# A change to a kernel

A Trainium2 kernel in raw Bass. Each change is traced through the code before it is run; then its result is given, and at the end why.

## The inputs

From the reference program:

~~~python
D_MODEL = 1024
BATCH = 1
SEQ = 512
DEPTH = 1
N_META = 16
EPS = 1e-6
POOL_WINDOWS = (2, 4, 8, 16)
N_POOL_GROUPS = 4
D_POOL = D_MODEL // 2
POOL_GROUP = D_POOL // N_POOL_GROUPS
N_HEADS = 8
D_LAT = D_MODEL // 8
N_IDX_HEADS = 8
D_IDX = 32
INDEX_SCALE = (N_IDX_HEADS ** -0.5) * (D_IDX ** -0.5)
ATTN_SCALE = D_LAT ** -0.5
Q_BLOCK = 128
TOP_K_MAX = 256
D_CONV = D_MODEL // 2
CONV_WIDTH = 3
N_BRANCH = 3
D_FF = -(-8 * D_MODEL // (3 * 256)) * 256
SPLITS = (D_POOL, N_HEADS * D_LAT, D_LAT, N_IDX_HEADS * D_IDX, D_IDX,
          N_IDX_HEADS, D_CONV, D_CONV, D_CONV, N_BRANCH * D_MODEL)
N_IN = sum(SPLITS)
PLE_DIM = 256
HEAD_DIM = 64
FOX_HEADS = 8
SB_HEADS = 8
FOX_WIDTH = FOX_HEADS * HEAD_DIM
SB_WIDTH = SB_HEADS * HEAD_DIM
D_FF_2 = 2816
FORGET_BIAS_INIT = 2.0
IN_SIZES = (FOX_WIDTH, FOX_WIDTH, FOX_WIDTH, FOX_HEADS, SB_WIDTH, SB_WIDTH, SB_WIDTH, D_MODEL, D_MODEL)
IN_WIDTH = 3 * FOX_WIDTH + FOX_HEADS + 3 * SB_WIDTH + 2 * D_MODEL
def setup_inputs(seed=0):
    out = dict(first_inputs(seed))
    for name, value in second_inputs(seed + 1).items():
        if name != "x":
            out[name + "_2"] = value
    return out
def setup_inputs(seed=0):
    import zlib
    import numpy as np
    out = dict(_drawn_inputs(seed))
    spreads = {}
    factors = {'b_gate': 8.0,
     'kv_norm_g': 3.856,
     'ffn1_norm_2': 2.801,
     'forget_bias_2': 45.992,
     'q_norm_2': 8.0,
     'k_norm_2': 8.0,
     'ffn2_norm_2': 3.363,
     'ple_norm_2': 54.576}
    for name, (base, spread) in spreads.items():
        noise = np.random.default_rng([zlib.crc32(name.encode()), seed]).standard_normal(out[name].shape)
        drawn = base * np.exp(spread * noise) if base else spread * noise
        out[name] = __import__('jax').numpy.asarray(drawn.astype(out[name].dtype))
    for name, factor in factors.items():
        out[name] = (out[name] * factor).astype(out[name].dtype)
    return out
~~~

## The kernel

This version passes the check below. Parts that the changes do not touch are left out, as marked.

~~~python
from contextlib import ExitStack
import concourse.bass as bass
from concourse import mybir
F32 = mybir.dt.float32
F32R = mybir.dt.float32r
ACT = mybir.ActivationFunctionType
ALU = mybir.AluOpType
AX = mybir.AxisListType
P = 128
D = 1024
DK = D // P
T = 512
META = 16
TM = T + META
HALF = TM // 2
ROW = 576
QB = T // P
CH = 2048
CW = CH // DK
EPS = 1e-6
HEADS = 8
D_LAT = 128
ATTN_SCALE = D_LAT ** -0.5
D_IDX = 32
INDEX_SCALE = HEADS ** -0.5 * D_IDX ** -0.5
TOP_K = T // 4
D_FF = 2816
FK = D_FF // P
HEAD_DIM = 64
DOWN_K = (8, 8, 6)
NEG = -1.0e30
UNITS = 4
TAKEN = -3.0e38
O_U, O_Q, O_C, O_QI, O_KI, O_CB, O_CC, O_CU, O_G = 0, 512, 1536, 1664, 1920, 1960, 2472, 2984, 3496
KW = D_IDX + HEADS
S_FQ, S_FK, S_FV, S_FL, S_SQ, S_SK, S_SV, S_GF, S_GS = 0, 512, 1024, 1536, 1544, 2056, 2568, 3080, 4104
C_LAT, C_QI, C_Q, C_U, C_CC, C_CU, C_CB, C_AC, C_GB, C_WB, C_O = 0, 1, 2, 6, 8, 10, 12, 14, 26, 30, 34
C_F = (38, 72, 135)
C_D = (60, 94, 157)
C_FQ, C_FK, C_FL, C_FV, C_SQ, C_SK, C_SV, C_GF, C_GS, C_MX, C_O2 = 106, 108, 110, 111, 113, 115, 117, 119, 123, 127, 131
C_PG, C_PP, N_CHUNKS = 169, 173, 174
V_N1, V_N2, V_FIN, V_F1, V_MX, V_F2, V_PL, V_BG, V_PS, V_CW, V_KV, V_QN, V_KN, V_ROWS, V_FP = (
    0, 8, 16, 24, 32, 40, 48, 56, 80, 84, 96, 97, 98, 99, 99)
STEPS, _n = [], 0
for _third in range(84):
    _k = 1 if _third < 40 or _third % 3 != 1 and _third < 82 else 0
    STEPS.append(range(_n, _n + _k))
    _n += _k
PAIRED = 2 * HEADS
SCORED = PAIRED * QB
DSA_STEPS = {6 + n * 54 // (QB * HEADS + QB - 1): n for n in range(QB * HEADS + QB)}
SCORES = [(q, h, k0, min(k0 + w, META + P * (q + 1)))
          for q in range(QB) for w in [META + P * (q + 1) if q < QB - 1 else HALF]
          for h in range(HEADS) for k0 in range(0, META + P * (q + 1), w)]
SCORE_LEAD = 4
# ... lines 56 to 61 stand in the diff
    return t[:, n, :] if isinstance(n, int) else t[:, bass.ds(n, 1), :].rearrange("p o t -> p (o t)")
def col(t, n):
    return t[:, n:n + 1] if isinstance(n, int) else t[:, bass.ds(n, 1)]
def build(nc, I, out):
    with ExitStack() as ctx:
        def sb(name, shape, dt=F32):
            return ctx.enter_context(nc.sbuf_tensor(name, shape, dt))
        def sem(name):
            return ctx.enter_context(nc.semaphore(name))
        hT = sb("hT", [P, DK, TM])
        vec = sb("vec", [P, V_ROWS + DK])
        xh = sb("xh", [P, DK, ROW], F32R)
        xl = sb("xl", [P, DK, ROW], F32R)
        eps = sb("eps", [P, 1])
        m8 = sb("m8", [P, 8])
        raw = sb("raw", [P, 2, CH])
        whi = sb("whi", [P, 2, CH], F32R)
        wlo = sb("wlo", [P, 2, CH], F32R)
        rs = sb("rs", [P, TM])
        rt = sb("rt", [P, TM])
        sq = sb("sq", [P, TM])
        ssum_start = (nc.sbuf_base + 31) // 32 * 32
        ssum = sb("ssum", [P, TM])
        ident = sb("ident", [P, P])
        identr = sb("identr", [P, P], F32R)
        ones = sb("ones", [P, P])
        causalr = sb("causalr", [P, P], F32R)
        strictr = sb("strictr", [P, P], F32R)
        first_start = (nc.sbuf_base + 31) // 32 * 32
        onesblk = sb("onesblk", [P, P])
        causal = sb("causal", [P, P])
        strict = sb("strict", [P, P])
        wi = sb("wi", [P, QB, HEADS])
        rest = sb("rest", [P, 3 * HEADS * QB])
        nmx = sb("nmx", [P, QB * HEADS])
        den = sb("den", [P, QB * HEADS])
        rden = sb("rden", [P, QB * HEADS])
        rtok = sb("rtok", [P, QB])
        fbias = sb("fbias", [8, 1])
        arena_cols = 27648
        lead = (128 - (nc.sbuf_base + 31) // 32 * 32) % 256 // 4
        if lead:
            sb("pad", [P, lead])
        start = (nc.sbuf_base + 31) // 32 * 32
        arena = sb("arena", [P, arena_cols])
        def at(name, off, shape, dt=F32):
            n = 1
            for s in shape[1:]:
                n *= s
            assert off + n <= arena_cols, name
            return nc.alloc_sbuf_tensor_at(name, shape, dt, offset=start + 4 * off)
# ... lines 113 to 116 left out
        cT = at("cT", 0, [P, TM])
        ctok = at("ctok", 528, [P, QB + 1, P])
# ... lines 119 to 122 left out
        al = at("al", 9472, [P, 4, T], F32R)
        coh = at("coh", 11520, [P, 4, T], F32R)
        col_ = at("col_", 13568, [P, 4, T], F32R)
        cl = at("cl", 15616, [P, TM])
        kw = at("kw", 16144, [KW, TM])
        qst = at("qst", 7424, [3 * D_IDX, HEADS, T], F32R)
        kst = at("kst", 11520, [3 * D_IDX, TM], F32R)
        qih = at("qih", 12048, [P, 2, T], F32R)
        qiT = at("qiT", 17200, [P, 2, T])
        rc = at("rc", 19280, [P, TM])
        u = at("u", 19808, [P, 4, TM])
        pooled = at("pooled", 15616, [P, 4, T])
        win = at("win", 17664, [P, 2, TM])
        cc = at("cc", 18720, [P, 4, TM])
        cv = [at("cv0", 20832, [P, TM])[:], at("cv1", 24432, [P, TM])[:]]
        cy = at("cy", 21360, [P, 4, T])
        pwt = at("pwt", 23408, [P, 4, P])
        co = at("co", 23920, [P, T])
        msum = at("msum", 15616, [P, DK, T])
        atl = at("atl", 7424, [P, HEADS, T], F32R)
        pT = at("pT", 11520, [P, QB + 1, T])
        lm = at("lm", 14080, [P, 2, TM])
        pr = at("pr", 23808, [P, 2, TM])
        gb = at("gb", 19712, [P, DK, T])
        mh = at("mh", 11520, [P, DK, T], F32R)
        ml = at("ml", 15616, [P, DK, T], F32R)
        qF = at("qF", 0, [P, 4, T])
        kF = at("kF", 2048, [P, 4, T])
        qS = at("qS", 4096, [P, 4, T])
        kS = at("kS", 6144, [P, 4, T])
        yfh = at("yfh", 0, [P, 4, T], F32R)
        yfl = at("yfl", 2048, [P, 4, T], F32R)
        ysh = at("ysh", 4096, [P, 4, T], F32R)
        ysl = at("ysl", 6144, [P, 4, T], F32R)
        vF = at("vF", 8192, [P, QB, HEADS, P], F32R)
        qt1 = [at(f"qt1{z}", 12288 + 2048 * z, [P, T], F32R) for z in range(2)]
        qt2 = [at(f"qt2{z}", 12800 + 2048 * z, [P, T], F32R) for z in range(2)]
        kt1 = [at(f"kt1{z}", 13312 + 2048 * z, [P, T], F32R) for z in range(2)]
        kt2 = [at(f"kt2{z}", 13824 + 2048 * z, [P, T], F32R) for z in range(2)]
        vS = [at("vS0", 12288, [P, QB, 4, P], F32R), at("vS1", 16384, [P, QB, 4, P], F32R)]
        qs = at("qs", 18432, [P, 4, T])
        fpTh = at("fpTh", 18432, [P, QB, T], F32R)
        fpTl = at("fpTl", 20480, [P, QB, T], F32R)
        rtq = at("rtq", 22528, [P, 4, T])
        pu = at("pu", 22528, [P, UNITS, T])
        sel = at("sel", 24576, [P, HEADS, P])
        rest_of = at("rest_of", 24576, [P, 2, T])
        fz = at("fz", 25600, [8, T])
        ft = at("ft", 26112, [8, T])
        fF = at("fF", 26624, [8, T])
        fFs = at("fFs", 27136, [8, T], F32R)
        sq1 = [at(f"sq1{z}", 25600 + 1536 * z, [P, T], F32R) for z in range(2)]
        sk1 = [at("sk10", 26112, [P, T], F32R), nc.alloc_sbuf_tensor_at("sk11", [P, T], F32R, offset=first_start)]
        sk2 = [at("sk20", 26624, [P, T], F32R), nc.alloc_sbuf_tensor_at("sk21", [P, T], F32R, offset=ssum_start)]
        ysum, yhalf = rt[:, 0:T], sq[:, 0:T]
        gates = at("gates", 8192, [P, 2 * DK, T])
        m2h = at("m2h", 16384, [P, DK, T], F32R)
        m2l = at("m2l", 20480, [P, DK, T], F32R)
        sg = at("sg", 0, [P, DK, T])
        pTh = at("pTh", 4096, [P, 2, T], F32R)
        pTl = at("pTl", 5120, [P, 2, T], F32R)
        ptT = at("ptT", 7168, [P, 2, T])
        ps = ctx.enter_context(nc.psum_tensor("ps", [P, 8, 512], F32))
        raw_in = [sem("raw_in0"), sem("raw_in1")]
        raw_taken = sem("raw_taken")
        w_hi = sem("w_hi")
        w_lo = sem("w_lo")
        hi_part, lo_part = sem("hi_part"), sem("lo_part")
        tile_done = sem("tile_done")
        acc_free = sem("acc_free")
        consts, ones_done = sem("consts"), sem("ones_done")
        x_in = [sem(f"x_in{n}") for n in range(DK)]
        lat_in, lat_hi, lat_lo = [sem("lat_in0"), sem("lat_in1")], sem("lat_hi"), sem("lat_lo")
        vec_in, misc_in = sem("vec_in"), sem("misc_in")
        hq_ln = sem("hq_ln")
        sq_done, ssum_done, xh_done, x_split = sem("sq_done"), sem("ssum_done"), sem("xh_done"), sem("x_split")
        ss_done, rt_done, rs_done = sem("ss_done"), sem("rt_done"), sem("rs_done")
        dve_seq = sem("dve_seq")
        act_seq = sem("act_seq")
        ks_hi, ks_lo, qi_hi, qst_hi, qst_lo, wi_turned, wi_done = (
            sem("ks_hi"), sem("ks_lo"), sem("qi_hi"), sem("qst_hi"), sem("qst_lo"), sem("wi_turned"), sem("wi_done"))
        sc_zero = sem("sc_zero")
        ks_dup, qst_dup = sem("ks_dup"), sem("qst_dup")
        s_ready, relu_done, score_acc = sem("s_ready"), sem("relu_done"), sem("score_acc")
        csq_done, css_done, crt_done, c_done, c_turned, ctok_done = (
            sem("csq_done"), sem("css_done"), sem("crt_done"), sem("c_done"), sem("c_turned"), sem("ctok_done"))
        pooled_done, mix_done, ah_done, a_split = sem("pooled_done"), sem("mix_done"), sem("ah_done"), sem("a_split")
        co_done, coh_done, co_split = sem("co_done"), sem("coh_done"), sem("co_split")
        sig_done, mul_done, m_done, mh_done, m_split = (
            sem("sig_done"), sem("mul_done"), sem("m_done"), sem("mh_done"), sem("m_split"))
        silu_done, h_done, h_hi, h_split = sem("silu_done"), sem("h_done"), sem("h_hi"), sem("h_split")
        xn_done, gain_done = sem("xn_done"), sem("gain_done")
        sq2_done, ssum2_done, ms2_done, rt2_done = sem("sq2_done"), sem("ssum2_done"), sem("ms2_done"), sem("rt2_done")
        att = {k: {n: sem(f"{k}_{n}") for n in (
            "lg_ready", "mx_done", "lg_read", "exp_done", "p_ready", "pt_ready", "pt_copy_a", "pt_copy_d", "pv_ready", "hi_done",
            "y_split", "st_hi", "st_lo", "st_dup0", "st_dup1", "o_half", "y_sum")} for k in ("dsa", "fox", "sb")}
        hq_done, hq_ss, hq_rt, hq_out = sem("hq_done"), sem("hq_ss"), sem("hq_rt"), sem("hq_out")
        rtok_turned, rtok_done = sem("rtok_turned"), sem("rtok_done")
        fz_done, ft_done, f_done, f_hi, f_rows, f_lo = (
            sem("fz_done"), sem("ft_done"), sem("f_done"), sem("f_hi"), sem("f_rows"), sem("f_lo"))
        v_hi, st_zero = sem("v_hi"), sem("st_zero")
        p_in, ph_done, p_split = sem("p_in"), sem("ph_done"), sem("p_split")
        o_done, o_out = sem("o_done"), sem("o_out")
        def bank(c, t):
            return 2 * t if isinstance(c, int) and (C_GB <= c < C_WB or C_SQ <= c < C_MX) else 4 * (c % 2) + 2 * t
        def n_cols(c):
            if c == C_LAT:
                return DK * (P + KW)
            if c == C_FL:
                return DK * HEADS
            for d in C_D:
                if d <= c < d + 12 and (c - d) % 3 == 2:
                    return DOWN_K[2] * CW
            return CH
        def raw_level(c, per, i):
            return lin(32 * (c // 2 + c % 2), 16 * per, i)
        def score_bank(n):
            return 2 * (n % 4) + 1
        def turn_bank(n):
            return 5 - n % 2
        def out_bank(h):
            return 7 - h % 2
        def values_of(h):
            return vF[:, :, h, :] if h < HEADS else vS[(h - HEADS) // 4][:, :, h % 4, :]
        def outputs_of(i):
            return (yfh[:, i, :], yfl[:, i, :]) if i < 4 else (ysh[:, i - 4, :], ysl[:, i - 4, :])
        def near(h):
            return slice(HEAD_DIM * (h % 2), HEAD_DIM * (h % 2) + HEAD_DIM)
        def far(h):
            return slice(HEAD_DIM * (1 - h % 2), HEAD_DIM * (1 - h % 2) + HEAD_DIM)
        def part_rows(part):
            return (0, 3, 6, DK)[part], (0, 3, 6, DK)[part + 1]
        def stacked_at(n):
            return (n + 6) // QB if n % QB == 2 and n + 6 < SCORED else None
        kin = "(k p) n -> p k n"
        w1 = I["w_in"][0].rearrange(kin, p=P)
# ... lines 259 to 261 left out
        def _(sp):
            def slot(c, k, w):
                return raw[:, c % 2, 0:k * w].rearrange("p (k n) -> p k n", k=k)
            def load(c, parts, per=0, i=None):
# ... lines 266 to 268 left out
                for dst, src in parts:
                    sp.dma_start(dst, src).then_inc(raw_in[c % 2], 16)
# ... lines 271 to 392 left out
        def _(pool):
            pool.memset(ident[:], 0.0).then_inc(consts, 1)
# ... lines 395 to 399 left out
            pool.affine_select(out=ident[:], in_=ident[:], compare_op=ALU.not_equal, fill=1.0, base=0, **tri).then_inc(consts, 1)
# ... lines 401 to 405 left out
            def low(c, per=0, i=None):
                n = n_cols(c) // 4
                pool.wait_ge(w_hi, lin(c + 1, per, i))
                for part in range(4):
                    cs = slice(n * part, n * part + n)
                    ins = pool.tensor_tensor(wlo[:, c % 2, cs], raw[:, c % 2, cs], whi[:, c % 2, cs].bitcast(F32), ALU.subtract)
# ... lines 412 to 435 left out
            for z, first in enumerate((0, 32, 64, 96)):
                pool.wait_ge(consts, 12 + z)
                pool.affine_select(out=sel[:], in_=sel[:], compare_op=ALU.not_equal, fill=1.0, base=-first,
# ... lines 439 to 449 left out
            def low_of_part(c, part):
# ... lines 451 to 456 left out
                for z in range(2):
                    cs = slice(CW * k0 + half * z, CW * k0 + half * z + half)
                    ins = pool.tensor_tensor(wlo[:, c % 2, cs], raw[:, c % 2, cs], whi[:, c % 2, cs].bitcast(F32), ALU.subtract)
# ... lines 460 to 496 left out
        def _(pe):
            def passes(o, s, w_of, xhi, xlo, first, last):
                pe.matmul(o, w_of(whi), xhi, start=first, stop=False)
# ... lines 500 to 504 left out
            def chunk(c, hi, lo, per=0, i=None, X=None, full=(False, False), widths=(P, P), between=None, steps=None, ready=None):
# ... lines 506 to 510 left out
                for t in range(2):
# ... lines 512 to 516 left out
                    for k in range(DK):
# ... lines 518 to 524 left out
                        if full[t]:
                            for z in range(2):
                                cs = slice(HALF * z, HALF * z + HALF)
                                mm = passes(ps[0:m, b + z, 0:HALF], s, w_of, hi[:, k, cs], lo[:, k, cs], k == 0, k == DK - 1)
                        else:
                            cs = slice(0, T) if hi.shape[2] == T else slice(META, TM)
                            mm = passes(ps[0:m, b, :], s, w_of, hi[:, k, cs], lo[:, k, cs], k == 0, k == DK - 1)
                        if k == DK - 1:
                            mm.then_inc(tile_done, 1)
# ... lines 534 to 538 left out
            def norm_sums(S, c):
                pe.wait_ge(ssum_done, 9 * (S + 1))
                if S == 0:
                    for z in range(2):
                        mm = pe.matmul(ps[:, 5 + 2 * z, 0:HALF], ones[:], ssum[:, HALF * z:HALF * z + HALF], start=True, stop=True)
                else:
                    mm = pe.matmul(ps[:, bank(c + 1, 0) + 1, :], ones[:], ssum[:, META:TM], start=True, stop=True)
                if S == 2:
                    pe.wait_ge(ssum2_done, 9)
                    mm = pe.matmul(ps[:, bank(c + 1, 1) + 1, :], ones[:], ssum2, start=True, stop=True)
                mm.then_inc(ss_done, 1)
            def pair(c, hi_a, lo_a, hi_b, lo_b, per, i, second_ready=None):
                s = c % 2
                pe.wait_ge(w_lo, lin(c + 1, per, i))
                for t in range(2):
                    pe.wait_ge(acc_free, lin(2 * (c - 2) + t + 1, 2 * per, i))
                    for z, (h, l) in enumerate(((hi_a, lo_a), (hi_b, lo_b))):
                        if z and second_ready is not None:
                            pe.wait_ge(att["fox"]["y_split"], second_ready)
                        for k in range(4):
                            o = CW * (4 * z + k) + P * t
                            mm = passes(ps[:, bank(c, t) + z, :], s, lambda wt: wt[:, s, o:o + P],
                                        h[:, k, :], l[:, k, :], k == 0, k == 3)
                    mm.then_inc(tile_done, 1)
            def ffn(f, S, X):
# ... lines 564 to 567 left out
                    for j in range(2):
                        chunk(c + 2 + j, xh, xl, 2, i)
                c = C_D[f]
                with pe.Fori(0, 2) as i:
                    for j in range(2):
                        for r, kn in enumerate(DOWN_K):
                            cr, k0 = c + 3 * j + r, sum(DOWN_K[:r])
                            pe.wait_ge(w_lo, lin(cr + 1, 6, i))
                            if j == 0:
                                pe.wait_ge(h_split, FK * f + k0 + kn)
                            for t in range(2):
                                if r == 0:
                                    pe.wait_ge(acc_free, lin(2 * (c - 2 + j) + t + 1, 4 * j + 2 * t + 6, i))
                                for k in range(kn):
                                    o = CW * k + P * t
                                    mm = passes(ps[:, bank(c + j, t), :], cr % 2, lambda wt: wt[:, cr % 2, o:o + P],
                                                fh[:, k0 + k, :], fl[:, k0 + k, :], r == 0 and k == 0, r == 2 and k == kn - 1)
                                mm.then_inc(tile_done, 1)
            pe.wait_ge(consts, 9)
            chunk(C_LAT, xh, xl, X=0, full=(True, True), widths=(P, KW))
            chunk(C_QI, xh, xl, steps=lambda t, k: norm_sums(0, C_QI) if (t, k) == (0, 5) else None)
            def latent_sums():
                pe.wait_ge(csq_done, 1)
                for z in range(2):
                    mm = pe.matmul(ps[:, 5 + 2 * z, 0:HALF], ones[:], sq[:, HALF * z:HALF * z + HALF], start=True, stop=True)
                mm.then_inc(css_done, 1)
                for q in range(QB):
                    mm = pe.transpose(ps[:, 1, HEADS * q:HEADS * q + HEADS], kw[D_IDX:KW, META + P * q:META + P * q + P],
                                      ident[D_IDX:KW, D_IDX:KW])
                mm.then_inc(wi_turned, 1)
            chunk(C_Q, xh, xl, between=latent_sums)
            def score(n):
                q, h, k0, k1 = SCORES[n]
                if n >= 4:
                    pe.wait_ge(score_acc, n - 3)
                pe.matmul(ps[:, score_bank(n), 0:k1 - k0], qst[:, h, P * q:P * q + P], kst[:, k0:k1],
                          start=True, stop=True).then_inc(s_ready, 1)
            for j in range(3):
                def run(t, k):
                    n = DK * (2 * j + t) + k - SCORE_LEAD
                    if n == 0:
                        pe.wait_ge(qst_dup, 16)
                        pe.wait_ge(qst_lo, 4)
                        pe.wait_ge(ks_dup, 16)
                        pe.wait_ge(ks_lo, 1)
                        pe.wait_ge(wi_done, 1)
                        pe.wait_ge(crt_done, 1)
                    if 0 <= n < len(SCORES):
                        score(n)
                chunk(C_Q + 1 + j, xh, xl, steps=run)
            def turn_latents():
# ... lines 619 to 626 stand in the diff
            for c in range(C_U + 1, C_CB):
                chunk(c, xh, xl, full=(True, True))
            chunk(C_CB, xh, xl)
            def mix_pools():
                pe.wait_ge(misc_in, 32)
                pe.wait_ge(acc_free, 2 * C_CB)
                for g in range(4):
                    pe.wait_ge(pooled_done, g + 1)
                    pe.matmul(ps[:, 2 * g + 1, :], pwt[:, g, :], pooled[:, g, :], start=True, stop=True).then_inc(mix_done, 1)
            chunk(C_CB + 1, xh, xl, between=mix_pools)
            with pe.Fori(0, 2) as i:
                for q in range(2):
                    c = C_AC + 3 * q
                    chunk(c, xh, xl, 6, i)
                    chunk(c + 1, xh, xl, 6, i)
                    if q == 0:
                        pe.wait_ge(a_split, 4)
                        pe.wait_ge(co_split, 4)
                    pair(c + 2, ah, al, coh, col_, 6, i)
            def attention(A, read, scores, key_tiles, value_piece, bank_left, extra=0):
                def qk(n):
                    if n >= 2:
                        pe.wait_ge(A[read], n - 1)
                    scores(n).then_inc(A["lg_ready"], 1)
                def step(n):
                    if n + 2 < QB * HEADS:
                        qk(n + 2)
# ... lines 654 to 661 stand in the diff
                        value_piece(h - 1, q).then_inc(A["pv_ready"], 1)
                    if n < QB * HEADS:
                        pe.wait_ge(A["p_ready"], n + 1)
                        key_tiles(n, q).then_inc(A["pt_ready"], 1)
                return qk, step
            A = att["dsa"]
            def dsa_scores(n):
                h, q = divmod(n, QB)
                w = META + P * (q + 1)
                b = 1 + 2 * (n % 2)
                mm = pe.matmul(ps[:, b, 0:min(w, 512)], qT[:, h, P * q:P * q + P], cT[:, 0:min(w, 512)], start=True, stop=True)
                if w > 512:
                    mm = pe.matmul(ps[:, b + 1, 0:w - 512], qT[:, h, P * q:P * q + P], cT[:, 512:w], start=True, stop=True)
                return mm
# ... lines 676 to 688 stand in the diff
            qk, step = attention(A, "mx_done", dsa_scores, dsa_turn, dsa_piece, dsa_split, extra=1)
            pe.wait_ge(acc_free, 2 * (C_GB - 1))
            qk(0)
            qk(1)
            for j in range(4):
                def run(t, k):
                    n = DSA_STEPS.get(2 * DK * j + DK * t + k)
                    if n == 0:
                        pe.wait_ge(acc_free, 2 * C_GB)
                    if n is not None:
                        step(n)
                chunk(C_GB + j, xh, xl, steps=run)
            pe.wait_ge(acc_free, 2 * C_WB)
            with pe.Fori(0, 2) as i:
                for j in range(2):
                    chunk(C_WB + j, ath, atl, 2, i, ready=(att["dsa"]["y_split"], 0))
            with pe.Fori(0, 2) as i:
                for j in range(2):
                    chunk(C_O + j, mh, ml, 2, i, ready=(m_split, 0))
            ffn(0, 1, 1)
            ffn(1, 2, 2)
            chunk(C_FQ, xh, xl, X=3, between=lambda: norm_sums(3, C_FQ))
            def head_sums(n):
                pe.wait_ge(hq_done, n + 1)
                if n >= 2:
                    pe.wait_ge(hq_rt, n - 1)
                pe.matmul(ps[:, 5 + 2 * (n % 2), :], onesblk[:], rtq[:, n % 4, :], start=True, stop=True).then_inc(hq_ss, 1)
            chunk(C_FQ + 1, xh, xl)
            pe.wait_ge(rs_done, 4)
            for q in range(QB):
                mm = pe.transpose(ps[:, 1, P * q:P * q + P], rs[:, META + P * q:META + P * q + P], ident[:])
            mm.then_inc(rtok_turned, 1)
            head_sums(0)
            head_sums(1)
            for n, c in ((2, C_FK), (4, C_FK + 1)):
                chunk(c, xh, xl)
                head_sums(n)
                head_sums(n + 1)
            def tokens(c, steps=None):
                s = c % 2
                pe.wait_ge(w_lo, c + 1)
                for t in range(2):
                    pe.wait_ge(acc_free, 2 * (c - (1 if c >= C_SQ else 2)) + t + 1)
                    for z in range(2):
                        q = 2 * t + z
                        o = ps[:, bank(c, t), CW * z:CW * z + CW]
                        for k in range(DK):
                            th, tl = (x[:, k, META + P * q:META + P * q + P] for x in (xh, xl))
                            ch, clo = (wt[:, s, CW * k:CW * k + CW] for wt in (whi, wlo))
                            pe.matmul(o, th, ch, start=k == 0, stop=False)
                            pe.matmul(o, th, clo, start=False, stop=False)
                            mm = pe.matmul(o, tl, ch, start=False, stop=k == DK - 1)
                            if z and k == DK - 1:
                                mm.then_inc(tile_done, 1)
# ... lines 743 to 746 left out
            for k in range(DK):
                mm = passes(ps[0:HEADS, bank(C_FL, 0), :], 0, lambda wt: wt[:, C_FL % 2, HEADS * k:HEADS * k + HEADS],
                            xh[:, k, META:TM], xl[:, k, META:TM], k == 0, k == DK - 1)
            mm.then_inc(tile_done, 2)
# ... lines 751 to 783 left out
            def value_piece(h, j):
                o, v = ps[:, out_bank(h), P * j:T], values_of(h)
                if j == 0:
                    pe.wait_ge(F["pt_copy_a"], QB * (h + 1))
                    pe.wait_ge(F["pt_copy_d"], QB * (h + 1))
# ... lines 789 to 791 left out
                pe.matmul(o, v[:, j, :], fpTl[:, j, P * j:T], start=False, stop=j == QB - 1).then_inc(F["pv_ready"], 1)
            def second_step(n):
# ... lines 794 to 796 left out
                if n < SCORED:
                    if n >= 2:
                        pe.wait_ge(F["pt_copy_a"], n - 1)
                        pe.wait_ge(F["pt_copy_d"], n - 1)
                    pe.wait_ge(F["p_ready"], n + 1)
                    for j in range(q + 1):
                        mm = pe.transpose(ps[:, turn_bank(n), P * j:P * j + P], pu[:, n % UNITS, P * j:P * j + P], ident[:])
                    mm.then_inc(F["pt_ready"], 1)
# ... lines 805 to 836 left out
            for n in range(DK):
                if n >= 4:
                    pe.wait_ge(acc_free, 2 * C_PP + n - 3)
                for k in range(2):
                    o = D * k + P * n
                    mm = passes(ps[:, 2 * (n % 4) + 1, :], 0, lambda wt: wt[:, C_PP % 2, o:o + P],
                                pTh[:, k, :], pTl[:, k, :], k == 0, k == 1)
                mm.then_inc(tile_done, 1)
        @block.scalar
        def _(act):
# ... lines 847 to 872 left out
            def root(S):
                act.wait_ge(ss_done, S + 1)
                if S == 0:
                    act.activation(rt[:, 0:HALF], ps[:, 5, 0:HALF], ACT.Sqrt, bias=eps[:], scale=1.0 / D)
                    act.activation(rt[:, HALF:TM], ps[:, 7, 0:HALF], ACT.Sqrt, bias=eps[:], scale=1.0 / D).then_inc(rt_done, 1)
                else:
                    c = {1: C_F[0], 2: C_F[1], 3: C_FQ, 4: C_F[2], 5: C_PG}[S]
                    act.activation(rt[:, META:TM], ps[:, bank(c + 1, 0) + 1, :], ACT.Sqrt,
                                   bias=eps[:], scale=1.0 / D).then_inc(rt_done, 1)
            def ffn(f, S, gain):
# ... lines 883 to 890 left out
                if f == 1:
                    act.wait_ge(ms2_done, 1)
                    act.activation(rt[:, META:TM], ssum2, ACT.Sqrt, bias=eps[:], scale=1.0 / D).then_inc(rt2_done, 1)
# ... lines 894 to 926 left out
            for n in range(DK):
                if n >= 2:
                    act.wait_ge(ssum_done, n)
                act.activation((sq, rt)[n % 2][:], hT[:, n, :], ACT.Square).then_inc(sq_done, 1)
# ... lines 931 to 944 left out
            act.activation(rt[:, 0:HALF], ps[:, 5, 0:HALF], ACT.Sqrt, bias=eps[:], scale=1.0 / D_LAT)
            act.activation(rt[:, HALF:TM], ps[:, 7, 0:HALF], ACT.Sqrt, bias=eps[:], scale=1.0 / D_LAT).then_inc(crt_done, 1)
# ... lines 947 to 963 left out
            act.wait_ge(c_turned, 1)
            act.activation(ctok[:, 0:QB, :].rearrange("p q d -> p (q d)"), ps[:, 5, :], ACT.Copy).then_inc(ctok_done, 1)
            act.activation(ctok[0:META, QB, :], ps[0:META, 7, 0:P], ACT.Copy).then_inc(ctok_done, 1)
# ... lines 967 to 996 left out
            def probabilities(A, n, src, dst):
                act.wait_ge(A["mx_done"], n + 1)
                act.activation(dst, src, ACT.Exp, bias=nmx[:, n:n + 1], scale=-1.0,
                               accum_out=den[:, n:n + 1]).then_inc(A["exp_done"], 1)
            def copy_turned(A, n, bank_no, turned, heads_kept):
                h, q = divmod(n, QB)
                act.wait_ge(A["pt_ready"], n + 1)
                if heads_kept == 2 and h >= 2:
                    act.wait_ge(A["pv_ready"], QB * (h - 1))
                if heads_kept == 1 and h >= 1:
                    act.wait_ge(A["pv_ready"], n - QB + 1)
# ... lines 1008 to 1012 left out
            def dsa_unit(n):
                w = META + P * (n % QB + 1)
                if n >= 2:
                    act.wait_ge(A["pt_ready"], n - 1)
# ... lines 1017 to 1019 left out
            for slot in range(4 * 2 * DK):
                n = DSA_STEPS.get(slot)
                if n is not None:
                    if n % QB == QB - 1 and n >= QB:
                        h = n // QB - 1
                        act.wait_ge(A["pv_ready"], QB * (h + 1))
                        act.activation(ath[:, h, :], ps[:, 7, :], ACT.Copy).then_inc(A["hi_done"], 1)
                    if n < QB * HEADS:
                        copy_turned(A, n, 5, pT, 1)
# ... lines 1029 to 1113 left out
            def fox_unit(n):
                w = P * (n % QB + 1)
                if n >= UNITS:
                    act.wait_ge(F["pt_ready"], n - UNITS + 1)
                act.wait_ge(F["lg_ready"], n + 1)
                probabilities(F, n, ps[:, 2 * (n % 2) + 1, 0:w], pu[:, n % UNITS, 0:w])
            def stick_unit(n):
                w = P * (n % QB + 1)
                z = ps[:, 2 * (n % 2) + 1, 0:w]
                act.wait_ge(F["pt_ready"], n - UNITS + 1)
# ... lines 1124 to 1130 left out
            def second_step(n):
# ... lines 1132 to 1142 left out
                if q == QB - 1 and h >= 1:
                    act.wait_ge(F["pv_ready"], QB * h)
# ... lines 1145 to 1194 left out
        def _(dve):
            steps = [0]
            def link(ins):
                ins.then_inc(dve_seq, 1)
                steps[0] += 1
                dve.wait_ge(dve_seq, steps[0])
# ... lines 1201 to 1222 left out
            def root(S):
                lo = 0 if S == 0 else META
                dve.wait_ge(rt_done, S + 1)
                dve.reciprocal(rs[:, lo:TM], rt[:, lo:TM]).then_inc(rs_done, 1)
                dve.wait_ge(rs_done, S + 1)
            def closing_root():
                r = ssum[:, META:TM]
                dve.wait_ge(rt_done, 3)
                link(dve.reciprocal(r, rt[:, META:TM]))
                link(dve.tensor_tensor(ssum2, r, r, ALU.mult))
                dve.tensor_tensor(ssum2, ssum2, ps[:, bank(C_F[1] + 1, 1) + 1, :], ALU.mult).then_inc(ms2_done, 1)
                dve.wait_ge(rt2_done, 1)
                link(dve.reciprocal(rsx, rt[:, META:TM]))
# ... lines 1236 to 1301 left out
            dve.tensor_copy(identr[:], ident[:])
# ... lines 1303 to 1309 left out
            for n in range(DK):
                dve.wait_ge(sq_done, n + 1)
                dve.wait_ge(ssum_done, n + 1)
                dve.tensor_tensor(ssum[:], ssum[:], (sq, rt)[n % 2][:], ALU.add).then_inc(ssum_done, 1)
# ... lines 1314 to 1344 left out
            def search():
                for q in range(QB):
# ... lines 1347 to 1349 left out
                    link(stt(diag, causal[:], -TAKEN / -NEG, diag, ALU.mult, ALU.add))
                    for _ in range(TOP_K // 8):
                        link(dve.max(m8[:], s))
                        link(dve.match_replace(s, m8[:], s, TAKEN))
                        yield
                    link(dve.tensor_scalar(s, s, TAKEN, NEG, ALU.not_equal, ALU.mult))
                    link(dve.tensor_tensor(diag, diag, causal[:], ALU.add))
# ... lines 1357 to 1367 left out
            link(dve.reciprocal(rc[:], rt[:]))
            stt(cT[:], cl[:], vec[:, V_KV:V_KV + 1], rc[:], ALU.mult, ALU.mult).then_inc(c_done, 1)
            def pool_group(g):
# ... lines 1371 to 1373 left out
                for d in range(g + 1):
                    sh, lo = 1 << d, (2 << d) - 1
                    nxt = win[:, d % 2, :]
                    link(dve.tensor_tensor(nxt[:, lo:TM], cur[:, lo:TM], cur[:, lo - sh:TM - sh], ALU.add))
# ... lines 1378 to 1391 left out
            for j in range(2):
                for t in range(2):
                    scaled_full(cv[t], C_CU + j, t)
                for t in range(2):
                    g = 2 * j + t
                    dve.wait_ge(acc_free, 2 * (C_CU + j) + t + 1)
                    link(dve.tensor_tensor(cv[t], cv[t], cc[:, g, :], ALU.mult))
                    link(dve.tensor_scalar(cy[:, g, :], cv[t][:, META - 2:TM - 2], vec[:, V_CW + g:V_CW + g + 1], None, ALU.mult))
                    for r in (1, 2):
                        w = V_CW + 4 * r + g
                        link(stt(cy[:, g, :], cv[t][:, META - 2 + r:TM - 2 + r], vec[:, w:w + 1], cy[:, g, :], ALU.mult, ALU.add))
                some_search(5 - 3 * j)
            def gated_conv(c):
                for t in range(2):
                    g = 2 * (c - C_CB) + t
                    if g:
                        dve.wait_ge(co_split, g)
                    scaled(co[:], c, t)
                    dve.wait_ge(acc_free, 2 * c + t + 1)
                    dve.tensor_tensor(co[:], co[:], cy[:, g, :], ALU.mult).then_inc(co_done, 1)
                    dve.wait_ge(coh_done, g + 1)
                    dve.wait_ge(co_done, g + 1)
                    dve.tensor_tensor(col_[:, g, :], co[:], coh[:, g, :].bitcast(F32), ALU.subtract).then_inc(co_split, 1)
            gated_conv(C_CB)
            for g in range(4):
                dve.wait_ge(ah_done, g + 1)
                stt(al[:, g, :], ps[:, 2 * g + 1, :], vec[:, V_PS + g:V_PS + g + 1], ah[:, g, :].bitcast(F32),
                    ALU.mult, ALU.subtract).then_inc(a_split, 1)
            gated_conv(C_CB + 1)
            dve.wait_ge(co_split, 4)
            for i in range(2):
                for q in range(2):
                    c = C_AC + 3 * q
                    for kind in range(2):
                        for t in range(2):
                            scaled(tmp[:, 2 * kind + t, :], c + kind, t, 6, i)
                        some_search(4)
                    for t in range(2):
                        done(c + 2, t, 6, i)
                        b = bank(c + 2, t)
                        dve.wait_ge(sig_done, lin(4 * q + 2 + t + 1, 8, i))
                        dve.tensor_tensor(tmp[:, t, :], tmp[:, t, :], ps[:, b, :], ALU.mult).then_inc(mul_done, 1)
                        dve.tensor_tensor(tmp[:, 2 + t, :], tmp[:, 2 + t, :], ps[:, b + 1, :], ALU.mult).then_inc(acc_free, 1)
                        dve.wait_ge(mul_done, lin(2 * q + t + 1, 4, i))
                        dve.wait_ge(acc_free, lin(2 * (c + 2) + t + 1, 12, i))
                        dve.tensor_tensor(one(msum, lin(2 * q + t, 4, i)), tmp[:, t, :], tmp[:, 2 + t, :], ALU.add).then_inc(m_done, 1)
                    dve.wait_ge(m_done, lin(2 * q + 2, 4, i))
                    some_search(4)
            some_search(1000)
            def normalise(A, n, probs):
                dve.wait_ge(A["exp_done"], n + 1)
                link(dve.reciprocal(rden[:, n:n + 1], den[:, n:n + 1]))
                dve.tensor_scalar(probs, probs, rden[:, n:n + 1], None, ALU.mult).then_inc(A["p_ready"], 1)
            A = att["dsa"]
            def dsa_unit(n):
                w, b = META + P * (n % QB + 1), 1 + 2 * (n % 2)
                logits = ps[:, b:b + 2, :].rearrange("p b k -> p (b k)")[:, 0:w]
                dve.wait_ge(A["lg_ready"], n + 1)
                if n >= 2:
# ... lines 1451 to 1462 stand in the diff
            for slot in range(4 * 2 * DK):
                if slot % DK == DK - 1:
                    scaled(gb[:, slot // DK, :], C_GB + slot // (2 * DK), slot // DK % 2)
                n = DSA_STEPS.get(slot)
                if n is None:
                    continue
                if n + 2 < QB * HEADS:
                    dsa_unit(n + 2)
                if n % QB == QB - 1 and n >= QB:
                    h = n // QB - 1
# ... lines 1473 to 1480 stand in the diff
                nn = lin(n, per, i)
                dve.wait_ge(mh_done, lin(m0 + n + 1, per, i))
                dve.tensor_tensor(one(lo_part, nn), buf, one(hi_part, nn).bitcast(F32), ALU.subtract).then_inc(m_split, 1)
            with dve.Fori(0, 2) as i:
                for n in range(4):
                    c, t = C_WB + n // 2, n % 2
                    g = one(gb, lin(n, 4, i))
                    done(c, t, 2, i)
                    dve.wait_ge(sig_done, lin(16 + n + 1, 4, i))
                    dve.tensor_tensor(g, g, ps[:, bank(c, t), :], ALU.mult).then_inc(acc_free, 1)
                    dve.wait_ge(acc_free, lin(2 * c + t + 1, 4, i))
                    dve.tensor_tensor(g, g, one(msum, lin(n, 4, i)), ALU.add).then_inc(m_done, 1)
                    dve.wait_ge(m_done, lin(DK + n + 1, 4, i))
                    merged(ml, mh, g, n, 0, 4, i)
            project(C_O, 1, V_N2)
            ffn(0, 1, 1.0, V_FP)
            ffn(1, 2, 0.5, V_MX)
            root(3)
            def head_scaled(n, c):
                if n >= 4:
                    dve.wait_ge(hq_out, n - 3)
                scaled(qs[:, n % 4, :], c, n % 2)
            def head_normed(n):
                dst, g = (qF, V_QN) if n < 4 else (kF, V_KN)
                dve.wait_ge(hq_rt, n + 1)
                r = rtq[:, n % 4, :]
                if n < 4:
                    link(dve.tensor_scalar(r, r, -(HEAD_DIM ** -0.5), None, ALU.mult))
                stt(dst[:, n % 4, :], qs[:, n % 4, :], vec[:, g:g + 1], r, ALU.mult, ALU.mult).then_inc(hq_out, 1)
            for n0, c in ((0, C_FQ), (2, C_FQ + 1), (4, C_FK), (6, C_FK + 1)):
                if n0 == 2:
                    dve.wait_ge(rtok_turned, 1)
                    dve.tensor_copy(rtok[:], ps[:, 1, :].rearrange("p (q t) -> p q t", q=QB)[:, :, 0]).then_inc(rtok_done, 1)
                head_scaled(n0, c)
                head_scaled(n0 + 1, c)
                if n0:
                    head_normed(n0 - 2)
                    head_normed(n0 - 1)
            dve.wait_ge(tile_done, 2 * C_FL + 2)
            dve.wait_ge(misc_in, 32)
            dve.tensor_tensor(fz[:], ps[0:HEADS, bank(C_FL, 0), :], rsx[0:HEADS], ALU.mult).then_inc(acc_free, 2)
            dve.wait_ge(acc_free, 2 * C_FL + 2)
            dve.tensor_scalar(fz[:], fz[:], fbias[:, 0:1], None, ALU.add).then_inc(fz_done, 1)
            head_normed(6)
            head_normed(7)
            dve.wait_ge(ft_done, 1)
            dve.wait_ge(fz_done, 1)
            link(stt(fz[:], fz[:], 0.0, ft[:], ALU.min, ALU.subtract))
            dve.wait_ge(consts, 12)
            dve.tensor_tensor_scan(fF[:], fz[:], fz[:], 0.0, ALU.add, ALU.bypass).then_inc(f_done, 1)
            dve.wait_ge(f_done, 1)
# ... lines 1532 to 1553 left out
            def fox_low(n):
# ... lines 1555 to 1557 left out
                dve.tensor_tensor(lo, ps[:, turn_bank(n), 0:P * (q + 1)].rearrange("p (j t) -> p j t", j=q + 1), hi.bitcast(F32),
                                  ALU.subtract).then_inc(F["pt_copy_d"], 1)
# ... lines 1560 to 1564 left out
            def stick_share(n):
# ... lines 1566 to 1568 left out
                link(dve.tensor_tensor_scan(rest[:, ::-1], rest[:, ::-1], rest[:, ::-1], 1.0, ALU.mult, ALU.bypass))
# ... lines 1570 to 1663 left out
~~~

## The check

Each version is built for the chip and then run in the instruction-level simulator with its race detector on. The run must end, and the outputs must be finite and agree with the reference within bounds. A version can fail by a data race, a semaphore race, a deadlock, NaN or inf, wrong values, a read of memory that it has not written, or a refusal by the build. The simulator fills memory that was never written with NaN and refuses most reads of bytes that still belong to an earlier tile. The race detector takes semaphore waits and drains, with what follows from them, as order. Queue order serves between TensorE's matmuls and transposes, except in the row-tile case below; on another engine it does not order a compute instruction's write after an earlier compute instruction's read, whatever the distance. It also counts as data races, when nothing orders them, two engines on one PSUM bank and 32-partition quadrant, reads included; two matmuls from different row tiles of one tiling mode into one bank and quadrant; and two Pool instructions in which different Q7 cores both read or both write the same 16 partitions, the cores being counted from each operand's start partition. A wait on an engine's compute instruction covers its earlier compute instructions. Most reads of SBUF or PSUM bytes last written under another tensor's name are refused, padding included.

## Change 1, to the kernel above

~~~diff
--- before.py
+++ after.py
@@ -56,6 +56,8 @@
 def score_window(j, t):
     first = DK * (2 * j + t) - SCORE_LEAD
     return range(max(first, 0), min(first + DK, len(SCORES)))
+def seen_from(j):
+    return max(P * j - META, 0)
 def lin(value, per=0, i=None):
     return value if i is None else i * per + value
 def one(t, n):
@@ -619,8 +621,8 @@
                 pe.wait_ge(score_acc, len(SCORES))
                 pe.wait_ge(c_done, 1)
                 for q in range(QB):
-                    pe.transpose(ps[:, 5, P * q:P * q + P], cT[:, META + P * q:META + P * q + P], ident[:])
-                pe.transpose(ps[0:META, 7, 0:P], cT[:, 0:META], ident[:]).then_inc(c_turned, 1)
+                    pe.transpose(ps[:, 5, P * q:P * q + P], cT[:, P * q:P * q + P], ident[:])
+                pe.transpose(ps[0:META, 7, 0:P], cT[:, T:TM], ident[:]).then_inc(c_turned, 1)
             pe.wait_ge(score_acc, len(SCORES) - 2)
             chunk(C_U, xh, xl, full=(True, True), between=turn_latents)
             pe.wait_ge(ctok_done, 2)
@@ -654,8 +656,8 @@
                     h, q = divmod(n, QB)
                     if 1 <= n <= QB * HEADS:
                         pe.wait_ge(A["pt_copy_a"], n)
-                        if extra:
-                            pe.wait_ge(A["pt_copy_d"], n)
+                    if extra and n >= 2:
+                        pe.wait_ge(A["pt_copy_d"], min(n - 1, QB * HEADS))
                     if h >= 1:
                         if q == 0:
                             bank_left(h - 1)
@@ -676,13 +678,16 @@
             def dsa_turn(n, q):
                 src = pr[:, n % 2]
                 for j in range(q + 1):
-                    pe.transpose(ps[:, 5, P * j:P * j + P], src[:, META + P * j:META + P * j + P], ident[:])
-                return pe.transpose(ps[0:META, 6, 0:P], src[:, 0:META], ident[:])
+                    pe.transpose(ps[:, 5, P * j:P * j + P], src[:, P * j:P * j + P], ident[:])
+                o = P * (n % 2)
+                return pe.transpose(ps[0:META, 6, o:o + P], src[:, P * (q + 1):P * (q + 1) + META], ident[:])
             def dsa_piece(h, q):
                 o = ps[:, 7, :]
-                if q == 0:
-                    pe.matmul(o, ctok[0:META, QB, :], pT[0:META, QB, :], start=True, stop=False)
-                return pe.matmul(o[:, P * q:T], ctok[:, q, :], pT[:, q, P * q:T], start=False, stop=q == QB - 1)
+                first = seen_from(q)
+                mm = pe.matmul(o[:, first:T], ctok[:, q, :], pT[:, q, first:T], start=q == 0, stop=False)
+                if q == QB - 1:
+                    mm = pe.matmul(o[:, seen_from(QB):T], ctok[0:META, QB, :], pT[0:META, QB, seen_from(QB):T], start=False, stop=True)
+                return mm
             def dsa_split(h):
                 if h >= 1:
                     pe.wait_ge(A["y_split"], h)
@@ -1451,12 +1456,16 @@
                     dve.wait_ge(A["exp_done"], n - 1)
                 dve.tensor_tensor_reduce(lm[:, n % 2, 0:w], logits, sc[:, n % QB, 0:w], -1.0, 3.0e38, ALU.add, ALU.min,
                                          nmx[:, n:n + 1]).then_inc(A["mx_done"], 1)
-            def dsa_meta(n):
+            def dsa_edge(n):
                 h, q = divmod(n, QB)
                 dve.wait_ge(A["pt_ready"], n + 1)
                 if h >= 1:
-                    dve.wait_ge(A["pv_ready"], n - QB + 1)
-                dve.tensor_copy(pT[0:META, QB, P * q:P * q + P], ps[0:META, 6, 0:P]).then_inc(A["pt_copy_d"], 1)
+                    dve.wait_ge(A["pv_ready"], min(n - QB + 2, QB * h))
+                c, o = seen_from(q + 1), P * (n % 2)
+                dve.tensor_copy(pT[0:META, q + 1, c:c + META],
+                                ps[0:META, 6, o + P - META:o + P]).then_inc(A["pt_copy_d"], 1)
+            for j in range(1, QB):
+                link(dve.memset(pT[:, j, seen_from(j):P * j], 0.0))
             for n in range(2):
                 dsa_unit(n)
                 normalise(A, n, pr[:, n % 2, 0:META + P * (n % QB + 1)])
@@ -1473,8 +1482,8 @@
                     dve.wait_ge(A["hi_done"], h + 1)
                     dve.tensor_tensor(atl[:, h, :], ps[:, 7, :], ath[:, h, :].bitcast(F32),
                                       ALU.subtract).then_inc(A["y_split"], 1)
-                if n < QB * HEADS:
-                    dsa_meta(n)
+                if 1 <= n <= QB * HEADS:
+                    dsa_edge(n - 1)
                 if n + 2 < QB * HEADS:
                     normalise(A, n + 2, pr[:, n % 2, 0:META + P * ((n + 2) % QB + 1)])
             def merged(lo_part, hi_part, buf, n, m0, per, i):
~~~

### Trace

1. The hunks, in order.
- `seen_from(j)`: new helper, values 0, 112, 240, 368, 496 for j = 0..4.
- `turn_latents`: key tiles of `cT` become columns 0:512 in four blocks (bank 5), plus 512:528 (bank 7).
- `step`: the `pt_copy_d` wait moves from n to `min(n - 1, 32)`, for n >= 2.
- `dsa_turn`, `dsa_piece`: `pr` is read from column `P*j`; the 16-key edge goes to `ps[0:META, 6, o:o+P]` with o = 0 or 128; the value matmuls into bank 7 cover `first:T`, `start=q == 0`, and the `QB` piece comes last.
- `dsa_edge` replaces `dsa_meta`: it writes `pT[0:16, q+1, c:c+16]` with a new `pv_ready` level; three memsets on `pT` are added.
- DVE loop: `dsa_edge(n - 1)` runs at step n.

2. Does the arithmetic hold? Unit (h, q) has queries 128q..128q+127 and w = 16 + 128(q+1) keys. Query i sees key positions up to 16 + i. Tile j starts at position 128j and is first seen by query 128j - 16 = `seen_from(j)`. `dsa_turn` reads up to column 128(q+1)+16 = w, inside what `normalise` wrote. The edge copy takes the last 16 queries, `o + P - META:o + P`, to columns c = 128(q+1) - 16: 112:128 for q = 0, 496:512 for q = 3. Rows 16..127 of `pT[:, j, seen_from(j):P*j]` come from the memsets; for j = 4 only rows 0:16 are read. `ctok` follows the same new tiling through the unchanged copies. The values agree.

3. Bank 7 accumulation. Piece 0 has first = 0, covers all 512 columns with `start=True`; later pieces add to subranges. The last matmul contracts 16 rows into the same bank right after a 128-row one. The old code ran this pair in the opposite order; a 16-row and a 128-row matmul are of different tiling modes, so the row-tile rule of the check does not reach them. `pv_ready` sits on the returned last matmul.

4. Is the edge written before the value matmul reads it? Piece q of head h-1 runs at step n = 4h+q and reads the edge of unit 4(h-1)+q-1 = n-5; for q = 3 the `QB` piece reads unit n-4. The wait `pt_copy_d >= n-1` covers units up to n-2. At n = 35 the wait is 32, which covers unit 31. The memsets precede every edge copy on DVE and each is linked, so the same wait covers them.

5. Does an edge copy overwrite something still being read? Unit m = 4h+q writes `pT[., q+1]`, read by piece q+1 of head h-1, count 4(h-1)+q+2 = m-QB+2. For q = 3 the reader is piece 3, count 4h, and the `min` gives 4h. For m = 4: 2. For m = 7: min(5, 4) = 4. For m = 31: min(29, 28) = 28. The levels match the readers.

6. Can the new levels deadlock? `dsa_edge(4)` at DVE step 5 needs `pv_ready >= 2`, raised in PE step 5, which waits for `pt_copy_a >= 5` and `pt_copy_d >= 4`; the latter comes from `dsa_edge(3)` at DVE step 4. `p_ready >= 6`, needed later in PE step 5, came from `normalise(A, 5)` at DVE step 3. `qk(n+2)` needs `mx_done >= n+1`, from DVE step n-2. `DSA_STEPS` holds n = 0..35, so `dsa_edge(31)` runs at step 32. No cycle appears in the printed waits.

7. Who writes the memset bytes earlier? `pT` starts at arena word 11520; `pT[:, 1, 112:128]` is words 12144..12160, j = 2 is 12784..12800, j = 3 is 13424..13440. All lie in `coh` (11520..13568), which PE reads in `pair(c + 2, ah, al, coh, col_, 6, i)`. Before the memsets DVE runs `done(c + 2, t, 6, i)` for the last pair; its body is left out, while `pair` raises `tile_done` per t. If `done` waits on that count the overwrite is ordered; nothing printed contradicts it.

8. Bank 6: what now separates PE's write from DVE's read? The edge transpose of unit n writes partitions 0..15 of bank 6; `dsa_edge` reads partitions 0..15 of bank 6. Both are quadrant 0. Before the change PE step n waited for `pt_copy_d >= n`, so the copy of unit n-1 was finished before the transpose of unit n.

9. Running the new waits.
- PE step 0: transpose into `ps[0:16, 6, 0:128]`, `pt_ready` = 1.
- PE step 1: `pe.wait_ge(A["pt_copy_a"], 1)`, no `pt_copy_d` wait since `n >= 2` fails, `p_ready >= 2` (given by the prologue `normalise`), then a transpose into `ps[0:16, 6, 128:256]`.
- DVE step 1: `dsa_unit(3)`, then `dsa_edge(0)` waits for `pt_ready >= 1` and reads `ps[0:16, 6, 112:128]`.
Does any chain order DVE's read of unit 0 against PE's write of unit 1? `dsa_unit(3)` waits for `lg_ready >= 4`, raised by `qk(3)` at the top of PE step 1, ahead of that transpose. Its `exp_done >= 2` is unit 1's exponential, which `p_ready >= 2` already follows. DVE is therefore not held behind the write. In the other direction PE's waits (`mx_done >= 2`, `p_ready >= 2`) come from DVE's prologue, and `pt_copy_a` comes from ACT after `pt_ready >= 1`; the printed ACT waits include none on `pt_copy_d`. The pair is unordered.

10. Middle trip, n = 10: PE waits for `pt_copy_d >= 9`, which covers units 0..8, then writes columns 0:128. `dsa_edge(9)` reads columns 240:256, waiting for `pt_ready >= 10` and `pv_ready >= min(7, 8) = 7`. Count 7 is raised by `value_piece(1, 2)` in PE step 10, directly before the transposes of unit 10, so the read is released just as PE heads for bank 6. PE's `p_ready >= 11` came from DVE step 8. Last trip, n = 31: the wait is 30, and unit 30's copy is again uncovered.

11. The alternating `o` keeps the bytes apart: the same half is reused only after unit n-2's copy, which the wait covers. Disjoint columns are not enough. The Trainium skill, "PSUM — Partial Sum Buffer", states that two engines on one bank and quadrant collide even at different addresses, and that guarding must go by bank and quadrant. The check counts such an unordered pair as a data race.

12. Remaining places. `ps[0:META, 6, o:o + P]` ends at column 256 of 512. The copy is fp32 PSUM to SBUF on DVE from partition 0, which is legal. No allocation grows. The memset of `pT[:, 1, 112:128]` is linked before `dsa_edge(0)` overwrites its first 16 rows.

13. Weighing. Values, written bytes, `pv_ready` levels and progress all check out. The one fault is the missing order between PE's transpose of unit n and DVE's copy of unit n-1 on bank 6, quadrant 0, first met at n = 1 and present on every schedule because no wait links the two. The forecast is a failure by a PSUM bank conflict reported as a data race.

Verdict before the run: it fails with a data race (chance of passing: 5 in 100).

### Result

The version failed with a data race.

~~~text
PsumBankConflict: PSUM bank conflict (core 0): DVE READ(ps) and the earlier PE WRITE(ps) both use PSUM bank 6, partitions 0-31, and nothing orders them: the earlier instruction is PE instruction #1675 and engine DVE is only synchronized with PE instructions through #1672.
Prior Instruction I-3133 :  PE Matmult out=[dt.float32@ps_set+3200:[[4096, 16], [1, 128]]] in=[dt.float32@ident_set:[[128, 128], [1, 128]], dt.float32@pr_81_set+784:[[1056, 128], [1, 16]]] start_tensor_calc=True stop_tensor_calc=True is_transpose=True tile_size=(128, 32) tile_position=(0, 0)  update:S[dsa_pt_ready]++1
Current Instruction I-11551 : DVE TensorCopy wait:S[dsa_pt_ready]>=1 out=[dt.float32@pT_79_set+624:[[2560, 16], [1, 16]]] in=[dt.float32@ps_set+3184:[[4096, 16], [1, 16]]]  update:S[dsa_pt_copy_d]++1
~~~

## Trying a fix

Steps 8 and 9 found it: PE's #1675 is the unit 1 transpose into bank 6, while DVE's copy of unit 0 is ordered only through #1672. PE needs `pt_copy_d >= n` after the value piece; calling `dsa_edge(n)` in step n keeps that wait from crossing `scaled` of the same slot.

~~~diff
--- before.py
+++ after.py
@@ -665,4 +665,6 @@
                     if n < QB * HEADS:
                         pe.wait_ge(A["p_ready"], n + 1)
+                        if extra and n >= 1:
+                            pe.wait_ge(A["pt_copy_d"], n)
                         key_tiles(n, q).then_inc(A["pt_ready"], 1)
                 return qk, step
@@ -1483,6 +1485,6 @@
                     dve.tensor_tensor(atl[:, h, :], ps[:, 7, :], ath[:, h, :].bitcast(F32),
                                       ALU.subtract).then_inc(A["y_split"], 1)
-                if 1 <= n <= QB * HEADS:
-                    dsa_edge(n - 1)
+                if n < QB * HEADS:
+                    dsa_edge(n)
                 if n + 2 < QB * HEADS:
                     normalise(A, n + 2, pr[:, n % 2, 0:META + P * ((n + 2) % QB + 1)])
~~~

Each bank 6 transpose now follows the previous edge copy. The new risk is a deadlock: `dsa_edge(n)` may need `pv_ready` n - 2, raised in PE step n + 1 before the new wait. That step's value piece needs only `pt_copy_d >= n`, and its `p_ready` comes from DVE step n - 1, so progress holds. A second fault among the left-out waits, such as around the memsets, is the remaining risk. Chance of passing: 87 in 100.

The patched version passed the check.

The run confirms the bank 6 order and that the new waits end; the patched version was not run on a chip. The patch cures the fault. It gives up the overlap that alternating `o` was for, and DVE's one-step lag; the wait also holds bank 5's transposes. "needs only" is too narrow: `pe.wait_ge(A["pt_copy_a"], n)` and `bank_left` wait too. Crossing `scaled` guesses at `chunk`'s left-out lines. Moving `dsa_edge` was not tested alone.

## Why change 1 failed

In the kernel before the change, `pe.wait_ge(A["pt_copy_d"], n)` kept the two engines apart on bank 6. The rule that decides the case stands in the message and in the Trainium skill, "PSUM — Partial Sum Buffer": two engines on one bank and quadrant collide even at disjoint columns. On a chip, whenever the two overlap in time, `PSUM_COLLISION` would be raised and the read would mostly return wrong data (not run).

The trace in hindsight. The forecast was right. Step 9 decided it by naming the pair that the message reports, and step 11 supplied the bank and quadrant rule.

Step 7 rested on the left-out body of `done`, step 9 on the printed ACT waits alone, step 2 on unprinted masks and `copy_turned` copies, and step 3 on an inference about tiling modes. The patched version keeps the memsets, `dsa_piece` and the `pv_ready` levels, and it passed, which settles steps 2, 3, 5 and 7 for the simulator. The trace named no second fault, and the run of the patched version showed none.

To carry over. When a change relaxes the wait between a TensorE write and another engine's PSUM read by alternating column ranges, check whether both ranges lie in one bank and 32-partition quadrant. If they do, waits must still order each write against every read of that bank and quadrant that could meet it, in one direction or the other.
